# A change to a kernel

A Trainium2 kernel in raw Bass. Each change is traced through the code before it is run; then its result is given, and at the end why.

## The inputs

From the reference program:

~~~python
D_MODEL = 1024
BATCH = 1
SEQ = 512
DEPTH = 1
DEC_BATCH = 8
DEC_SEQ = 1
PAST_LEN = 1024
PAGE_SIZE = 128
MIX_WIDTH = D_MODEL
CONV_CH = MIX_WIDTH // 2
CONV_K = 31
HEAD_DIM = 64
N_HEADS = (MIX_WIDTH - CONV_CH) // HEAD_DIM
N_KV = 2
GQA_R = N_HEADS // N_KV
ROT_DIM = HEAD_DIM // 4
ROPE_THETA = 500000.0
CMP_LEN = 32
CMP_STRIDE = 16
CMP_HIDDEN = 2 * HEAD_DIM
SEL_BLOCK = 64
N_SEL = 16
WINDOW = 512
Q_BLOCK = 64
D_FF = 4 * D_MODEL
N_IN = 2 * CONV_CH + N_HEADS * HEAD_DIM + 6 * N_KV * HEAD_DIM + 3 * N_HEADS
EPS = 1e-6
NEG = -1e30
kernel_name = 'hymba_conformer_nsa_decode_step'
~~~

The reference program's inputs, by name, type and shape:

~~~text
x_prompt: float32 [1, 512, 1024]
x_sample: float32 [8, 1, 1024]
cache_k_cmp: float32 [1, 80, 128, 2, 64]
cache_v_cmp: float32 [1, 80, 128, 2, 64]
cache_k_sel: float32 [1, 80, 128, 2, 64]
cache_v_sel: float32 [1, 80, 128, 2, 64]
cache_k_win: float32 [1, 8, 512, 2, 64]
cache_v_win: float32 [1, 8, 512, 2, 64]
cache_conv: float32 [1, 8, 30, 512]
page_table: int32 [8, 8]
g_pre_mix: float32 [1, 1024]
w_in: float32 [1, 1024, 2328]
conv_w: float32 [1, 31, 512]
conv_b: float32 [1, 512]
conv_ln_g: float32 [1, 512]
conv_ln_b: float32 [1, 512]
cmp_k_w1: float32 [1, 32, 64, 128]
cmp_k_b1: float32 [1, 128]
cmp_k_w2: float32 [1, 128, 64]
cmp_k_pe: float32 [1, 32, 64]
cmp_v_w1: float32 [1, 32, 64, 128]
cmp_v_b1: float32 [1, 128]
cmp_v_w2: float32 [1, 128, 64]
cmp_v_pe: float32 [1, 32, 64]
w_out: float32 [1, 1024, 1024]
g_post_mix: float32 [1, 1024]
g_pre_ffn: float32 [1, 1024]
w_up: float32 [1, 1024, 4096]
w_down: float32 [1, 4096, 1024]
g_post_ffn: float32 [1, 1024]
~~~

## The kernel

This version passes the check below. Parts that the changes do not touch are left out, as marked.

~~~python
from contextlib import ExitStack
import numpy as np
import concourse.bass as bass
from concourse import mybir
F32 = mybir.dt.float32
F32R = mybir.dt.float32r
BF16 = mybir.dt.bfloat16
I32 = mybir.dt.int32
U32 = mybir.dt.uint32
ALU = mybir.AluOpType
ACT = mybir.ActivationFunctionType
AX = mybir.AxisListType
P = 128
D = 1024
KT = D // P
TP = 512
NS = 8
T = TP + NS
HT = T // 2
QT = TP // P
CH = 512
CT = CH // P
TAPS = 31
HD = 64
NH = 8
G = 2
R = NH // G
PAST = 1024
PAGE = 128
NPG = PAST // PAGE
WIN = 512
STRIDE = 16
NCH_S = PAST // STRIDE
NCH_P = TP // STRIDE
NBLK = PAST // 64
EPS = 1e-6
NEG = -1e30
B_KV, B_Q, B_CK, B_CV, B_OUT, B_FFN = 4, 7, 9, 10, 11, 15
N_BLOCKS = B_FFN + 32
N_Z = 18
BW = KT * 2 * P
V_GPRE, V_CB, V_LG, V_LB, V_GPOST, V_GPRE2, V_GPOST2 = 0, 8, 12, 16, 20, 28, 36
V_B1, V_CW, V_PE = 44, 46, 46 + CT * TAPS
N_VEC = V_PE + 32
C_ID, C_PERM, C_COS, C_SIN = 0, 128, 256, 256 + T
C_MASK = C_SIN + T
C_VIS = C_MASK + 128
C_VISB = C_VIS + 128
C_HM = C_VISB + 128
C_BM = C_HM + 24
C_RS = C_BM + 8
C_EB = C_RS + 64
C_OV = C_EB + 64
C_J = C_OV + 16
C_CI = C_J + 14
C_PAR = C_CI + 2
N_C = C_PAR + 2
ROPE = (1, 0, 1, 0, 1, 0, 1, 1, 1, 1)
TOKSLOT = {0: 0, 1: 1, 2: 2, 4: 3}
UNITS = [(r, g, br, i) for r in range(R) for g in range(G) for br in range(2) for i in range(QT)]
N_UNITS = len(UNITS)
def FILL(u):
    return u // 4 * 17 + u % 4 * 4
def W2E(u):
    return u + 1 + (2 if u >= 3 else 0) + (4 if u >= 7 else 0)
DV_CMAX, DV_WMAX, DV_PN, DV_SMAX, DV_P = 1, 8, 12, 23, 33
DP_PN, DP_IM1, DP_IM2, DP_PT, DP_OT = 1, 2, 3, 4, 5
TV_SUM, TV_XC = 3, 4
TV_NRM = TV_XC + CT + 1
def hymba_step(nc, A):
    ctx = ExitStack()
    with ctx:
        def psum(name):
            return ctx.enter_context(nc.psum_tensor(name, [P, 2, 512], F32))
        def sem(name):
            return ctx.enter_context(nc.semaphore(name))
        def region(*groups):
            out, most = {}, 0
            for group in groups:
                size = 0
                with ExitStack() as scope:
                    for name, shape, dt in group:
                        out[name] = scope.enter_context(nc.sbuf_tensor(name, shape, dt))
                        n = int(np.prod(shape[1:])) * (2 if dt == BF16 else 4)
                        size += -(-n // 32) * 32
                most = max(most, size)
            ctx.enter_context(nc.sbuf_tensor("space_of_" + groups[0][0][0], [P, most // 4], F32))
            return out
        def sb(name, shape, dt=F32):
            return ctx.enter_context(nc.sbuf_tensor(name, shape, dt))
        xT = sb("xT", [P, KT, T])
        wraw = [sb(f"wraw{i}", [P, BW]) for i in range(2)]
        wH = [sb(f"wH{i}", [P, BW], F32R) for i in range(2)]
        wL = [sb(f"wL{i}", [P, BW], F32R) for i in range(2)]
        vec = sb("vec", [P, N_VEC])
        ones = sb("ones", [P, 2, P])
        epsc = sb("epsc", [P, 1])
        zero = sb("zero", [P, 1])
        ident = sb("ident", [P, P])
        sq = [sb(f"sq{i}", [P, T]) for i in range(2)]
        rb = sb("rb", [P, T])
# ... lines 102 to 107 left out
        actH, actL = a["actH"], a["actL"]
# ... lines 109 to 112 left out
        base_pre = [
            ("cst", [P, N_C - C_PERM], F32), ("identb", [P, P], BF16), ("maskb", [P, P], BF16),
            ("uP", [P, CT, TAPS - 1 + TP], F32), ("uS", [P, CT, NS, TAPS], F32), ("yC", [P, CT, T], F32),
            ("qT", [P, R, T], F32), ("kz", [P, 2, G, TP], F32), ("knew", [P, 2, NS], F32),
            ("vtok", [P, 2, QT + 1, P], F32), ("gtok", [P, QT + 1, 24], F32), ("w2", [P, 2, HD], F32),
            ("biasc", [P, 2], F32), ("kcBD", [P, HD], F32), ("vcBD", [P, 2, P], F32),
            ("pt_i", [P, 12], I32), ("idx", [P, 12], U32),
        ]
        ffn = [("hH", [P, 16, T], F32R), ("hL", [P, 16, T], F32R), ("fs", [P, KT, T], F32),
               ("rl0", [P, T], F32), ("rl1", [P, T], F32), ("h20", [P, T], F32), ("h21", [P, T], F32)]
        inproj = [("sg", [P, T], F32), ("zr0", [P, T], F32), ("zr1", [P, T], F32), ("zr2", [P, T], F32),
                  ("t1", [P, T], F32), ("t2", [P, T], F32), ("kf0", [P, T], F32), ("kf1", [P, T], F32),
                  ("ktok", [P, 4, QT + 1, P], F32), ("gT", [24, T], F32),
                  ("wg", [P, KT * 24], F32), ("wgH", [P, KT * 24], F32R), ("wgL", [P, KT * 24], F32R)]
        XW = 324
        cmp_ = [("XH0", [P, KT, XW], F32R), ("XH1", [P, KT, XW], F32R),
                ("XL0", [P, KT, XW], F32R), ("XL1", [P, KT, XW], F32R),
                ("hc0", [P, 320], F32), ("hc1", [P, 320], F32)]
        attn = [("KTb0", [P, 1536], F32), ("KTb1", [P, 1536], F32), ("PT", [P, 832], F32), ("PTn", [8, 128], F32),
# ... lines 132 to 143 left out
        with ExitStack() as pre:
            for name, shape, dt in base_pre:
                out[name] = pre.enter_context(nc.sbuf_tensor(name, shape, dt))
            for group in (inproj, cmp_, attn, tail):
                with ExitStack() as scope:
                    for name, shape, dt in group:
                        out[name] = scope.enter_context(nc.sbuf_tensor(name, shape, dt))
# ... lines 151 to 154 left out
        (sg, zr0, zr1, zr2, t1, t2, kf0, kf1, ktok, gT, wg, wgH, wgL) = (out[n] for n, _, _ in inproj)
        zr, kf = [zr0, zr1, zr2], [kf0, kf1]
        XH, XL = [out["XH0"], out["XH1"]], [out["XL0"], out["XL1"]]
        hc = [out["hc0"], out["hc1"]]
        (KTb0, KTb1, PT, PTn, Ss, Sw, Pd, Sc0, pnT, im1, im2, sb0, tj, tg, gB, nw, dsm, Qc, Qpad, od,
         Pb0, Pb1, Pb2, PTb0, PTb1, Pc0, Pc1, PcT, smc, smx, sms, smr) = (out[n] for n, _, _ in attn)
        KTb, Pb, PTb, Pc = [KTb0, KTb1], [Pb0, Pb1, Pb2], [PTb0, PTb1], [Pc0, Pc1]
        ysm, ac0, ac1, mixT = (out[n] for n, _, _ in tail)
        ac = [ac0, ac1]
        hH, hL, fs, rl0, rl1, h20, h21 = (out[n] for n, _, _ in ffn)
        rl, h2 = [rl0, rl1], [h20, h21]
        def C(c0, n, p0=0, p1=P):
            return cst[p0:p1, c0 - C_PERM:c0 - C_PERM + n]
        PA, PB, PR, PS = psum("PA"), psum("PB"), psum("PR"), psum("PS")
        PZ = [PA, PB]
        s_vec, s_cst, s_x, s_misc, s_wg, s_pt, s_us = (sem(n) for n in (
            "vec_loaded", "const_loaded", "x_loaded", "w2_loaded", "wg_loaded", "pt_loaded", "us_loaded"))
        s_raw = [sem(f"block_loaded{i}") for i in range(2)]
        s_whi, s_split, s_wgs = sem("block_hi"), sem("block_split"), sem("wg_split")
        s_init, s_initd, s_idx = sem("pool_init"), sem("dve_init"), sem("idx_ready")
        s_grp = sem("group_done")
        s_gmm = sem("gates_done")
        s_sq, s_st, s_std, s_rinv = sem("squared"), sem("mean_fed"), sem("std_ready"), sem("rinv_ready")
        s_nt, s_nh, s_nl = sem("norm_tmp"), sem("norm_hi"), sem("norm_lo")
# ... lines 179 to 182 left out
        s_out = sem("stores_done")
# ... lines 184 to 194 left out
        s_cS, s_cX, s_cP, s_cT, s_cE = (sem(n) for n in ("pc_scores", "pc_exp", "pc_probs", "pc_turned", "pc_evac"))
        s_cV = sem("pc_dve")
        s_pei, s_pel, s_pec = sem("xh_zeroed"), sem("xl_zeroed"), sem("pe_col_lo")
        s_tokst = sem("tokens_stored")
        s_S, s_mx, s_ex, s_pn, s_T, s_ev, s_pv, s_oh, s_ol = (sem(n) for n in (
            "att_scores", "att_max", "att_exp", "att_norm", "att_turned", "att_evac", "att_pv", "att_ohi", "att_olo"))
        s_sm = sem("att_small")
        s_tv, s_ta, s_tp = sem("tail_dve"), sem("tail_act"), sem("tail_pe")
        s_evt = sem("tile_evacuated")
        s_res = sem("residual_step")
        s_h2, s_hh, s_hl = sem("h_squared"), sem("h_hi"), sem("h_lo")
        s_fz = sem("fs_zeroed")
        s_y = sem("y_ready")
        block = ctx.enter_context(nc.Block())
        NORMS = range(4)
        A_wblk = A["wblk"]
        @block.sync
        def _(sp):
            sp.dma_start(vec[:, :], A["vecs"]).then_inc(s_vec, 16)
            sp.dma_start(ident[:, :], A["consts"][:, 0:P]).then_inc(s_vec, 16)
            sp.dma_start(xT[:, :, :], A["x_fm"]).then_inc(s_x, 16)
            for b in range(2):
                sp.dma_start(wraw[b][:, :], A_wblk[b]).then_inc(s_raw[b], 16)
            sp.dma_start(cst[:, :], A["consts"][:, P:N_C]).then_inc(s_cst, 16)
            sp.dma_start(uS[:, :, :, :], A["us0"]).then_inc(s_us, 16)
            sp.dma_start(wg[:, :], A["wgate"]).then_inc(s_wg, 16)
            sp.dma_start(w2[:, :, :], A["w2"]).then_inc(s_misc, 16)
            with sp.Fori(0, (N_BLOCKS - 3) // 2) as i:
                for s in range(2):
                    sp.wait_ge(s_split, 2 * i + 1 + s)
                    sp.dma_start(wraw[s][:, :], A_wblk[bass.ds(2 * i + 2 + s, 1)].rearrange("o p n -> (o p) n"))\
                        .then_inc(s_raw[s], 16)
            sp.wait_ge(s_split, N_BLOCKS - 2)
            sp.dma_start(wraw[0][:, :], A_wblk[N_BLOCKS - 1]).then_inc(s_raw[0], 16)
            for k in range(KT):
                sp.wait_ge(s_y, k + 1)
                sp.dma_start(A["y_fm"][:, k, :], xT[:, k, :]).then_inc(s_out, 16)
            sp.wait_ge(s_out, 16 * (KT + 4))
            sp.wait_ge(s_tokst, 16 * 10)
            sp.wait_ge(s_kcd, 16 * 2)
        @block.gpsimd
        def _(pool):
# ... lines 237 to 244 left out
            pool.wait_ge(s_init, 8)
            def split(b, s, raw_count, free_sem=None, free_count=0):
                pool.wait_ge(s_raw[s], raw_count)
                if free_sem is not None:
                    pool.wait_ge(free_sem, free_count)
                pool.tensor_tensor(wH[s][:, :], wraw[s][:, :], zero[:, :].broadcast_to([P, BW]), ALU.add)\
                    .then_inc(s_whi, 1)
                pool.wait_ge(s_whi, b + 1)
                pool.tensor_tensor(wL[s][:, :], wraw[s][:, :], wH[s][:, :].bitcast(F32), ALU.subtract)\
                    .then_inc(s_split, 1)
            split(0, 0, 16)
            split(1, 1, 16)
            pool.wait_ge(s_pt, 16)
            pool.wait_ge(s_cst, 16)
            pool.tensor_scalar(idx[:, 0:4], pt_i[:, 0:4], 8.0, C(C_CI, 1), ALU.mult, ALU.add).then_inc(s_idx, 1)
            pool.tensor_scalar(idx[:, 4:12], pt_i[:, 4:12], 16.0, C(C_CI + 1, 1), ALU.mult, ALU.add)\
                .then_inc(s_idx, 1)
# ... lines 262 to 266 left out
            pool.wait_ge(s_wgs, 1)
            pool.tensor_tensor(wgL[:, :], wg[:, :], wgH[:, :].bitcast(F32), ALU.subtract).then_inc(s_wgs, 1)
            split(8, 0, 16 * 5, s_grp, 14)
            split(9, 1, 16 * 5, s_grp, 16)
# ... lines 271 to 292 left out
            def dec_load(i):
                kv, b = divmod(i, NS)
                pool.indirect_dma_start(rks[i % 2][:, :], None, pools_s[kv],
                                        bass.IndirectOffsetOnAxis(ap=idx[:, 4 + b:5 + b], axis=0))\
                    .then_inc(s_dec[i % 2], 16)
                pool.dma_start(rkw[i % 2][:, :], wins[kv][b]).then_inc(s_dec[i % 2], 16)
            pool.wait_ge(s_xt, FILL(7) + 5)
            dec_load(0)
            dec_load(1)
            split(11, 1, 16 * 6, s_cmm, 4)
            split(12, 0, 16 * 7, s_cmm, 8)
            for i in range(2, 2 * NS):
                if i < NS + 2:
                    pool.wait_ge(s_kt, 3 * (i - 1))
                else:
                    pool.wait_ge(s_dpv, i - NS - 1)
                dec_load(i)
            with pool.Fori(0, (N_BLOCKS - 13) // 2) as i:
                for s in (1, 0):
                    e = 1 - s
                    split(13 + 2 * i + e, s, 16 * (7 + i + e), s_grp, 20 + 4 * i + 2 * e)
        @block.scalar
        def _(act):
            def squares(norm, src, ready=None, first=0, step=1):
                for k in range(KT):
                    n = norm * KT + k
                    if n >= 2:
                        act.wait_ge(s_st, n - 1)
                    if ready is not None:
                        act.wait_ge(ready, first + step * k)
                    act.activation(sq[k % 2][:, :], src[:, k, :], ACT.Square).then_inc(s_sq, 1)
                act.wait_ge(s_st, KT * (norm + 1))
                act.activation(rb[:, :].rearrange("p (a b) -> p a b", a=2), PS[:, :, 0:HT], ACT.Sqrt,
                               bias=epsc[:, :]).then_inc(s_std, 1)
            def norm_hi(norm_split, ring):
                for k in range(KT):
                    n = norm_split * KT + k
                    act.wait_ge(s_nt, n + 1)
                    act.activation(actH[:, k, :], ring[k % 2][:, :], ACT.Copy).then_inc(s_nh, 1)
            act.wait_ge(s_x, 16)
            act.wait_ge(s_init, 8)
            squares(0, xT)
            norm_hi(0, [t1, t2])
            def tok_evac(c):
                act.wait_ge(s_tok, c + 1)
                dst = vtok[:, (c - 3) // 2] if c in (3, 5) else ktok[:, TOKSLOT[c]]
                act.activation(dst[:, 0:QT, :], PS[:, 0, :].rearrange("p (t d) -> p t d", t=QT), ACT.Copy)\
                    .then_inc(s_tokA, 1)
            def store_tok(c):
                act.wait_ge(s_tokA, c + 1)
                act.wait_ge(s_tokD, c + 1)
                src = vtok[:, (c - 3) // 2] if c in (3, 5) else ktok[:, TOKSLOT[c]]
                act.dma_start(A["p_rows"][c].rearrange("(t p) d -> p t d", p=P), src[:, 0:QT, :])\
                    .then_inc(s_kcd if c < 2 else s_tokst, 16)
                dst = A["s_rows"][c] if c < 4 else A["s_win"][c - 4][:, WIN - 1, :]
                act.dma_start(dst, src[0:NS, QT, :]).then_inc(s_tokst, 16)
            def kz_copies(bi, kfi):
                act.wait_ge(s_rope, kfi + 1)
                for g in range(G):
                    h = slice(g * HD, (g + 1) * HD)
                    act.activation(kz[h, bi, g, :], kf[kfi % 2][h, 0:TP], ACT.Copy).then_inc(s_kzc, 1)
                act.activation(knew[:, bi, :], kf[kfi % 2][:, TP:T], ACT.Copy).then_inc(s_kzc, 1)
            act.wait_ge(s_init, 8)
            for n in range(N_Z):
                if n < 8:
                    if n % 2 == 0:
                        act.wait_ge(s_grp, n + 1)
                        if n >= 2:
                            act.wait_ge(s_u, 3 * (n // 2))
                        act.activation(sg[:, :].rearrange("p (a b) -> p a b", a=2), PZ[0][:, :, 0:HT], ACT.Sigmoid)\
                            .then_inc(s_sig, 1)
                else:
                    z = n - 8
                    act.wait_ge(s_grp, n + 1)
                    if z >= 3:
                        if ROPE[z - 3]:
# ... lines 369 to 372 left out
                    act.activation(zr[z % 3][:, :].rearrange("p (a b) -> p a b", a=2), PZ[n % 2][:, :, 0:HT],
                                   ACT.Copy, scale=(HD ** -0.5 if z >= 6 else 1.0)).then_inc(s_z, 1)
                    if z == 4:
                        kz_copies(0, 1)
# ... lines 377 to 384 left out
            act.wait_ge(s_u, 3 * CT)
            act.dma_start(A["pconv"], uP[:, :, TP:TP + TAPS - 1]).then_inc(s_out, 16)
            act.dma_start(A["sconv"], uS[:, :, :, 1:TAPS]).then_inc(s_out, 16)
            for kv in range(2):
                act.dma_start(A["s_win"][kv][:, 0:WIN - 1, :], A["win_rows"][kv][:, 1:WIN, :]).then_inc(s_out, 16)
            def x_evac(f, dst, src):
                act.wait_ge(s_xt, f + 1)
                act.activation(dst, src, ACT.Copy).then_inc(s_xh, 1)
            def gelu(u):
                kv, pr = divmod(u, 4)
                n = 320 if pr == 3 else 256
                act.wait_ge(s_cmm, u + 1)
                act.wait_ge(s_bias, kv + 1)
                if u >= 2:
                    act.wait_ge(s_w2m, u - 1)
                act.activation(hc[u % 2][:, 0:n], PA[:, u % 2, 0:n], ACT.Gelu_apprx_tanh,
                               bias=biasc[:, kv:kv + 1]).then_inc(s_gelu, 1)
            for u in range(8):
                kv, pr = divmod(u, 4)
# ... lines 404 to 418 left out
            for b in range(NS):
                if b >= 2:
                    act.wait_ge(s_sc, b - 1)
                act.wait_ge(s_kt, 3 * b + 1)
                act.activation(KTb[b % 2][:, 0:512], PR[:, 0, :], ACT.Copy).then_inc(s_ktA, 1)
                act.wait_ge(s_kt, 3 * b + 3)
                act.activation(KTb[b % 2][:, 1024:1536], PS[:, 0, :], ACT.Copy).then_inc(s_ktA, 1)
            act.wait_ge(s_sc, NS + 1)
            act.activation(Ss[:, 0:PAST].rearrange("p (a b) -> p a b", a=2), PA[0:64, :, :], ACT.Copy).then_inc(s_dA, 1)
            act.activation(Sw[:, 0:WIN], PB[0:64, 0, :], ACT.Copy).then_inc(s_dA, 1)
            act.wait_ge(s_dV, DV_CMAX)
            act.activation(Sc0[:, 0:63], PB[0:64, 1, 0:63], ACT.Exp, bias=dsm[:, 0:1], accum_out=dsm[:, 1:2])\
# ... lines 431 to 437 left out
            act.wait_ge(s_dP, DP_PT)
            act.activation(PT[:, 0:512], PR[:, 0, :], ACT.Copy).then_inc(s_dA, 1)
            act.wait_ge(s_dpv, NS)
            act.activation(od[:, :].rearrange("p (a b) -> p a b", a=2), PA[0:8, :, :], ACT.Copy).then_inc(s_dA, 1)
            act.wait_ge(s_dP, DP_OT)
            for g in range(G):
# ... lines 444 to 447 left out
            for i in range(QT):
# ... lines 449 to 451 left out
                act.activation(PcT[:, :, i * P:(i + 1) * P],
                               PR[:, i % 2, 0:256].rearrange("p (a q) -> p a q", a=2), ACT.Copy).then_inc(s_cE, 1)
            for s in range(N_UNITS + 2):
                if s < N_UNITS:
# ... lines 456 to 459 left out
                    act.activation(Pb[s % 3][:, 0:(i + 1) * P], PZ[s // 2 % 2][:, s % 2, 0:(i + 1) * P], ACT.Exp,
                                   bias=smx[:, s:s + 1], accum_out=sms[:, s:s + 1]).then_inc(s_ex, 1)
                if s >= 2:
                    u = s - 2
# ... lines 464 to 469 left out
                if s >= 4 and s - 4 >= 15 and (s - 4) % 16 == 15:
                    rr = (s - 4) // 16
                    act.wait_ge(s_pv, 16 * (rr + 1))
                    act.activation(actH[:, CT + rr, 0:TP], PS[:, rr % 2, :], ACT.Copy).then_inc(s_oh, 1)
            act.wait_ge(s_pv, N_UNITS)
            act.activation(actH[:, KT - 1, 0:TP], PS[:, 1, :], ACT.Copy).then_inc(s_oh, 1)
            for t in range(CT):
                act.wait_ge(s_tv, TV_XC + t)
                if t >= 2:
                    act.wait_ge(s_tp, t)
                act.activation(sq[t % 2][:, :], yC[:, t, :], ACT.Square).then_inc(s_ta, 1)
            act.wait_ge(s_tp, 1 + CT)
            act.activation(rb[:, :].rearrange("p (a b) -> p a b", a=2), PR[:, :, 0:HT], ACT.Sqrt, bias=epsc[:, :])\
                .then_inc(s_ta, 1)
            for t in range(CT):
                act.wait_ge(s_tv, TV_NRM + t)
                if t >= 2:
                    act.wait_ge(s_tv, TV_NRM + CT + t - 2)
                act.activation(ac[t % 2][:, :], yC[:, t, :], ACT.Silu, scale=vec[:, V_LG + t:V_LG + t + 1],
                               bias=vec[:, V_LB + t:V_LB + t + 1]).then_inc(s_ta, 1)
                act.wait_ge(s_ta, CT + 2 + 2 * t)
                act.activation(actH[:, t, :], ac[t % 2][:, :], ACT.Copy).then_inc(s_ta, 1)
            squares(1, mixT, s_evt, 1)
            squares(2, xT, s_res, 2, 2)
            norm_hi(1, [ac0, ac1])
            with act.Fori(0, 2) as fh:
                with act.Fori(0, 4) as j:
                    for c in range(4):
                        f = 16 * fh + 4 * j + c
                        act.wait_ge(s_evt, 8 + 24 * fh + 4 * j + c + 1)
                        act.wait_ge(s_hl, f + 1)
                        act.activation(h2[c % 2][:, :], rl[c % 2][:, :], ACT.Square).then_inc(s_h2, 1)
                        act.wait_ge(s_h2, f + 1)
                        act.activation(hH[:, bass.ds(4 * j + c, 1), :].rearrange("p o t -> p (o t)"),
                                       h2[c % 2][:, :], ACT.Copy).then_inc(s_hh, 1)
            squares(3, fs, s_evt, 8 + 48 - 8 + 1)
        @block.vector
        def _(dve):
            def chain(ins, sm, n):
                ins.then_inc(sm, 1)
                dve.wait_ge(sm, n)
            def rinv(norm):
                dve.wait_ge(s_std, norm + 1)
                dve.reciprocal(rb[:, :], rb[:, :]).then_inc(s_rinv, 1)
                dve.wait_ge(s_rinv, norm + 1)
            def norm_apply(norm_split, g0, ring):
                for k in range(KT + 1):
                    if k < KT:
                        n = norm_split * KT + k
                        if k >= 2:
                            dve.wait_ge(s_nl, n - 1)
                        dve.scalar_tensor_tensor(out=ring[k % 2][:, :], in0=xT[:, k, :],
                                                 scalar=vec[:, g0 + k:g0 + k + 1], in1=rb[:, :],
                                                 op0=ALU.mult, op1=ALU.mult).then_inc(s_nt, 1)
                    if k >= 1:
                        n = norm_split * KT + k - 1
                        dve.wait_ge(s_nh, n + 1)
                        dve.tensor_tensor(actL[:, k - 1, :], ring[(k - 1) % 2][:, :],
                                          actH[:, k - 1, :].bitcast(F32), ALU.subtract).then_inc(s_nl, 1)
            dve.wait_ge(s_vec, 32)
            rinv(0)
# ... lines 531 to 539 left out
            def conv(t, n):
                for _ in range(n):
# ... lines 542 to 546 left out
                    for hf in range(2):
# ... lines 548 to 551 left out
                        else:
                            dve.wait_ge(s_tap, last[t, hf])
                            ins = dve.scalar_tensor_tensor(out=dst, in0=src, scalar=w, in1=dst, op0=ALU.mult,
                                                           op1=ALU.add)
                        ins.then_inc(s_tap, 1)
                        steps[0] += 1
                        last[t, hf] = steps[0]
            nrope = [0]
            def rope(z):
# ... lines 561 to 563 left out
                if j >= 1:
                    dve.wait_ge(s_rope, j)
                dve.tensor_tensor(t1[:, :], zr[z % 3][:, :], C(C_COS, T), ALU.mult).then_inc(s_t1, 1)
                dve.wait_ge(s_rot, j + 1)
                dve.tensor_tensor(t2[:, :].rearrange("p (a b) -> p a b", a=2), PR[:, :, 0:HT],
                                  C(C_SIN, T).rearrange("p (a b) -> p a b", a=2), ALU.mult).then_inc(s_rot2, 1)
                dve.wait_ge(s_t1, j + 1)
                dve.wait_ge(s_rot2, j + 1)
# ... lines 572 to 575 left out
                else:
                    dst = qT[:, j - 3, :]
                dve.tensor_tensor(dst, t1[:, :], t2[:, :], ALU.add).then_inc(s_rope, 1)
            def tok_evac_s(c):
                dve.wait_ge(s_tok, c + 1)
                dst = vtok[0:NS, (c - 3) // 2] if c in (3, 5) else ktok[0:NS, TOKSLOT[c]]
                dve.tensor_copy(dst[:, QT, :], PS[0:NS, 1, 0:P]).then_inc(s_tokD, 1)
            for n in range(N_Z + 2):
                if n < 8:
                    if n % 2 == 1:
                        t = n // 2
                        dve.wait_ge(s_grp, n + 1)
                        dve.wait_ge(s_sig, t + 1)
                        dve.tensor_tensor(uP[:, t, TAPS - 1:TAPS - 1 + HT], PB[:, 0, 0:HT], sg[:, 0:HT], ALU.mult)\
# ... lines 590 to 677 left out
            def v(ins):
                ins.then_inc(s_dV, 1)
                nv[0] += 1
                dve.wait_ge(s_dV, nv[0])
# ... lines 682 to 741 left out
            nc_ = [0]
            def cv(ins):
                ins.then_inc(s_cV, 1)
                nc_[0] += 1
                dve.wait_ge(s_cV, nc_[0])
# ... lines 747 to 768 left out
            for s in range(N_UNITS + 1):
# ... lines 770 to 774 left out
                if s >= 1:
# ... lines 776 to 779 left out
                    dve.wait_ge(s_sm, 2 * u + 1)
                    dve.reciprocal(smr[:, u:u + 1], sms[:, u:u + 1]).then_inc(s_sm, 1)
                    dve.wait_ge(s_sm, 2 * u + 2)
                    gc = 8 * (1 + br) + g * R + r
                    dve.tensor_scalar(Pb[u % 3][:, 0:(i + 1) * P], Pb[u % 3][:, 0:(i + 1) * P], smr[:, u:u + 1],
                                      gtok[:, i, gc:gc + 1], ALU.mult, ALU.mult).then_inc(s_pn, 1)
                if s >= 4 and s - 4 >= 15 and (s - 4) % 16 == 15:
                    rr = (s - 4) // 16
                    dve.wait_ge(s_oh, rr + 1)
                    dve.tensor_tensor(actL[:, CT + rr, 0:TP], PS[:, rr % 2, :], actH[:, CT + rr, 0:TP].bitcast(F32),
                                      ALU.subtract).then_inc(s_ol, 1)
            dve.wait_ge(s_oh, R)
            dve.tensor_tensor(actL[:, KT - 1, 0:TP], PS[:, 1, :], actH[:, KT - 1, 0:TP].bitcast(F32), ALU.subtract)\
                .then_inc(s_ol, 1)
            tv = [0]
            def tvi(ins, wait=True):
                ins.then_inc(s_tv, 1)
                tv[0] += 1
                if wait:
                    dve.wait_ge(s_tv, tv[0])
# ... lines 800 to 806 left out
            for t in range(CT):
                y3 = yC[:, t, :].rearrange("p (a b) -> p a b", a=2)
                tvi(dve.tensor_tensor(y3, y3, PS[:, :, 0:HT], ALU.subtract), wait=False)
            assert tv[0] == TV_XC - 1 + CT
            dve.wait_ge(s_ta, CT + 1)
            tvi(dve.reciprocal(rb[:, :], rb[:, :]))
            for t in range(CT):
                tvi(dve.tensor_tensor(yC[:, t, :], yC[:, t, :], rb[:, :], ALU.mult), wait=False)
            assert tv[0] == TV_NRM - 1 + CT
            for t in range(CT):
                dve.wait_ge(s_ta, CT + 1 + 2 * (t + 1))
                tvi(dve.tensor_tensor(actL[:, t, :], ac[t % 2][:, :], actH[:, t, :].bitcast(F32), ALU.subtract),
                    wait=False)
            dve.wait_ge(s_tv, tv[0])
            def evac(k, dst):
                dve.wait_ge(s_grp, N_Z + k + 1)
                dve.tensor_copy(dst.rearrange("p (a b) -> p a b", a=2), PZ[k % 2][:, :, 0:HT]).then_inc(s_evt, 1)
            for k in range(KT):
                evac(k, mixT[:, k, :])
            def residual(i, src, g0):
                for k in range(KT):
                    dve.scalar_tensor_tensor(out=src[:, k, :], in0=src[:, k, :], scalar=vec[:, g0 + k:g0 + k + 1],
                                             in1=rb[:, :], op0=ALU.mult, op1=ALU.mult).then_inc(s_res, 1)
                    dve.wait_ge(s_res, 2 * KT + k + 1 if i else 2 * k + 1)
                    ins = dve.tensor_tensor(xT[:, k, :], xT[:, k, :], src[:, k, :], ALU.add)
                    ins.then_inc(s_y if i else s_res, 1)
            dve.wait_ge(s_evt, KT)
            rinv(1)
            residual(0, mixT, V_GPOST)
            dve.wait_ge(s_res, 2 * KT)
            rinv(2)
            norm_apply(1, V_GPRE2, [ac0, ac1])
            dve.wait_ge(s_nl, 2 * KT)
            dve.wait_ge(s_out, 16 * 4)
            for hf in range(2):
                dve.memset(fs[:, 4 * hf:4 * hf + 4, :], 0.0).then_inc(s_hl, 1)
            dve.wait_ge(s_hl, 2)
            GB = 26
            with dve.Fori(0, 2) as fh:
                with dve.Fori(0, 4) as j:
                    for c in range(4):
                        dve.wait_ge(s_grp, GB + 32 * fh + 4 * j + c + 1)
                        dve.tensor_scalar(rl[c % 2][:, :].rearrange("p (a b) -> p a b", a=2), PZ[c % 2][:, :, 0:HT],
                                          0.0, None, ALU.max).then_inc(s_evt, 1)
                        dve.wait_ge(s_hh, 16 * fh + 4 * j + c + 1)
                        dve.tensor_tensor(hL[:, bass.ds(4 * j + c, 1), :].rearrange("p o t -> p (o t)"),
                                          h2[c % 2][:, :],
                                          hH[:, bass.ds(4 * j + c, 1), :].rearrange("p o t -> p (o t)").bitcast(F32),
                                          ALU.subtract).then_inc(s_hl, 1)
                with dve.Fori(0, 4) as mp:
                    dve.wait_ge(s_evt, 24 * fh + 24)
                    for c in range(2):
                        dve.wait_ge(s_grp, GB + 32 * fh + 16 + 4 * mp + 2 + c + 1)
                        f3 = fs[:, bass.ds(2 * mp + c, 1), :].rearrange("p o (a b) -> p (o a) b", a=2)
                        dve.tensor_tensor(f3, f3, PZ[c % 2][:, :, 0:HT], ALU.add).then_inc(s_evt, 1)
            dve.wait_ge(s_evt, 8 + 48)
            rinv(3)
            residual(1, fs, V_GPOST2)
        @block.tensor
        def _(pe):
            def feed_mean(norm, ready_sem, ready0, o, dst, tiles):
                for k in range(tiles):
                    pe.wait_ge(ready_sem, ready0 + k + 1)
                    for hf in range(2):
                        mm = pe.matmul(dst[:, hf, 0:HT], ones[:, o, :], sq[k % 2][:, hf * HT:(hf + 1) * HT],
                                       start=(k == 0), stop=(k == tiles - 1))
                    mm.then_inc(s_tp if norm is None else s_st, 1)
            def group(s, c, pz, src_h, src_l, k0=0, first=True, last=True, nk=KT):
                for hf in range(2):
                    cols = slice(hf * HT, (hf + 1) * HT)
                    for k in range(nk):
                        w = slice(k * 2 * P + c * P, k * 2 * P + (c + 1) * P)
                        for i, (W_, X_) in enumerate(((wH, src_h), (wH, src_l), (wL, src_h))):
                            mm = pe.matmul(pz[:, hf, 0:HT], W_[s][:, w], X_[:, k0 + k, cols],
                                           start=(first and k == 0 and i == 0),
                                           stop=(last and k == nk - 1 and i == 2))
                mm.then_inc(s_grp, 1)
            pe.wait_ge(s_init, 8)
            feed_mean(0, s_sq, 0, 0, PS, KT)
            def rot(z, j):
                pe.wait_ge(s_z, z + 1)
                if j == 0:
                    pe.wait_ge(s_cst, 16)
                else:
                    pe.wait_ge(s_rot2, j)
                for hf in range(2):
                    mm = pe.matmul(PR[:, hf, 0:HT], C(C_PERM, P), zr[z % 3][:, hf * HT:(hf + 1) * HT],
                                   start=True, stop=True)
                mm.then_inc(s_rot, 1)
            def turn_tok(c):
# ... lines 897 to 906 left out
                for t in range(QT):
                    pe.transpose(PS[:, 0, t * P:(t + 1) * P], src[:, t * P:(t + 1) * P], ident[:, :])
                pe.transpose(PS[0:NS, 1, 0:P], src[:, TP:T], ident[:, :]).then_inc(s_tok, 1)
            pe.wait_ge(s_vec, 32)
            pe.wait_ge(s_rinv, 1)
            pe.wait_ge(s_nl, KT)
            for n in range(N_Z):
                b, c = divmod(n, 2)
                pe.wait_ge(s_split, b + 1)
                if 2 <= n < 10:
                    if n % 2 == 0:
# ... lines 918 to 968 left out
            def cmp_mm(u):
                kv, pr = divmod(u, 4)
                N = (258, 256, 256, 320)[pr]
# ... lines 972 to 1035 left out
            def key_scores(b):
                pe.wait_ge(s_ktA, 2 * b + 2)
                pe.wait_ge(s_ktD, b + 1)
                if b == 0:
                    pe.wait_ge(s_q, 6)
                    pe.wait_ge(s_w2e, W2E(7))
                q = Qpad[:, b * 64:(b + 1) * 64]
                f, l = b == 0, b == NS - 1
                pe.matmul(PA[0:64, 0, :], q, KTb[b % 2][:, 0:512], start=f, stop=l)
                pe.matmul(PA[0:64, 1, :], q, KTb[b % 2][:, 512:1024], start=f, stop=l)
                pe.matmul(PB[0:64, 0, :], q, KTb[b % 2][:, 1024:1536], start=f, stop=l)
                pe.matmul(PB[0:64, 1, 0:64], q, kcS[:, b * 64:(b + 1) * 64], start=f, stop=l).then_inc(s_sc, 1)
# ... lines 1048 to 1093 left out
            def pc_scores(i):
                for r in range(R):
                    mm = pe.matmul(PZ[i // 2][:, i % 2, r * 64:(r + 1) * 64], qT[:, r, i * P:(i + 1) * P], kcBD[:, :],
                                   start=True, stop=True)
                mm.then_inc(s_cS, 1)
            def pc_turn(i):
                pe.wait_ge(s_cV, 9 * i + 9)
                if i >= 2:
                    pe.wait_ge(s_cE, i - 1)
                for rp in range(2):
                    mm = pe.transpose(PR[:, i % 2, rp * P:(rp + 1) * P], Pc[i % 2][:, rp * P:(rp + 1) * P], ident[:, :])
                mm.then_inc(s_cT, 1)
# ... lines 1106 to 1151 left out
            feed_mean(None, s_ta, 0, 1, PR, CT)
            pe.wait_ge(s_tv, TV_NRM - 1 + 2 * CT)
            pe.wait_ge(s_ex, N_UNITS)
            for k in range(KT):
                b = B_OUT + k // 2
                pe.wait_ge(s_split, b + 1)
                if k >= 2:
                    pe.wait_ge(s_evt, k - 1)
                group(b % 2, k % 2, PZ[k % 2], actH, actL)
            feed_mean(1, s_sq, KT, 0, PS, KT)
            pe.wait_ge(s_std, 2)
            feed_mean(2, s_sq, 2 * KT, 0, PS, KT)
            pe.wait_ge(s_nl, 2 * KT)
            pe.wait_ge(s_evt, KT)
            with pe.Fori(0, 2) as fh:
                with pe.Fori(0, 4) as j:
                    for q in range(2):
                        s = (B_FFN + q) % 2
                        pe.wait_ge(s_split, B_FFN + 16 * fh + 2 * j + q + 1)
                        for c in range(2):
                            pe.wait_ge(s_evt, 24 * fh + 4 * j + 2 * q + c + 7)
                            group(s, c, PZ[c], actH, actL)
                with pe.Fori(0, 4) as mp:
                    pe.wait_ge(s_hl, 16 * fh + 18)
                    for q in range(2):
                        s = (B_FFN + q) % 2
                        pe.wait_ge(s_split, B_FFN + 16 * fh + 8 + 2 * mp + q + 1)
                        for c in range(2):
                            if q == 0:
                                pe.wait_ge(s_evt, 24 * fh + 16 + 2 * mp + c + 7)
                            group(s, c, PZ[c], hH, hL, q * KT, q == 0, q == 1)
            feed_mean(3, s_sq, 3 * KT, 0, PS, KT)
def kernel(**inputs):
    import concourse.bacc as bacc
    from concourse.bass_utils import run_bass_kernel_spmd
    x = {n: np.asarray(v) for n, v in inputs.items()}
    f32 = np.float32
    def tiles(w):
        return w.reshape(-1, P, w.shape[-1]).transpose(1, 0, 2)
    def fm(v):
        return v.reshape(-1, P).T
    def chunks(n):
        return x[n].reshape(-1, STRIDE, G, HD).transpose(0, 2, 1, 3).reshape(-1, STRIDE * P)
# ... lines 1195 to 1209 left out
    for fh in range(2):
# ... lines 1211 to 1243 left out
    def rows(m):
        return np.concatenate([m, np.zeros((P - m.shape[0], m.shape[1]))], 0).astype(f32)
    same = (r64[:, None] // 4 == r64[None, :] // 4)
    consts = np.concatenate(
        [np.eye(P), perm, cos, sin, mask, vis, np.where(vis, 0, NEG),
         rows(r64[:, None] % 8 == np.arange(24)[None, :] % 8), rows(r64[:, None] // 8 == np.arange(8)[None, :]),
         rows(same), rows(np.arange(8)[:, None] == r64[None, :] // 8), rows(ov),
         rows(np.tile(np.arange(1, 15), (64, 1))), np.stack([p % 8, p % 16, p // 8 % 2 == 0, p // 8 % 2 == 1], 1)], 1).astype(f32)
# ... lines 1252 to 1258 left out
    ins = {"wblk": wblk, "wgate": wgate, "vecs": vecs, "consts": consts, "x_fm": tiles(xs.T), "us0": us0,
           "w2": np.stack([x["cmp_k_w2"][0], x["cmp_v_w2"][0]], 1), "pt_rep": pt_rep,
           "pool_kc": chunks("cache_k_cmp"), "pool_vc": chunks("cache_v_cmp"),
           "pool_ks": x["cache_k_sel"].reshape(-1, 1024), "pool_vs": x["cache_v_sel"].reshape(-1, 1024),
           "cwk": x["cache_k_win"].reshape(NS, WIN, P), "cwv": x["cache_v_win"].reshape(NS, WIN, P)}
# ... lines 1264 to 1272 left out
    for name, v in ins.items():
        v = np.ascontiguousarray(v)
        arrays[name + "_dram"] = v
        A[name] = nc.dram_tensor(name + "_dram", v.shape, mybir.dt.from_np(v.dtype), kind="ExternalInput").ap()
    for name, shape in outs.items():
        A[name] = nc.dram_tensor(name + "_dram", shape, F32, kind="ExternalOutput").ap()
# ... lines 1279 to 1293 left out
~~~

## The check

Each version is built for the chip and then run in the instruction-level simulator with its race detector on. The run must end, and the outputs must be finite and agree with the reference within bounds. A version can fail by a data race, a semaphore race, a deadlock, NaN or inf, wrong values, a read of memory that it has not written, or a refusal by the build. The simulator fills memory that was never written with NaN and refuses most reads of bytes that still belong to an earlier tile. The race detector takes semaphore waits and drains, with what follows from them, as order. Queue order serves between TensorE's matmuls and transposes, except in the row-tile case below; on another engine it does not order a compute instruction's write after an earlier compute instruction's read, whatever the distance. It also counts as data races, when nothing orders them, two engines on one PSUM bank and 32-partition quadrant, reads included; two matmuls from different row tiles of one tiling mode into one bank and quadrant; and two Pool instructions in which different Q7 cores both read or both write the same 16 partitions, the cores being counted from each operand's start partition. A wait on an engine's compute instruction covers its earlier compute instructions. Most reads of SBUF or PSUM bytes last written under another tensor's name are refused, padding included.

## Change 1, to the kernel above

~~~diff
--- before.py
+++ after.py
@@ -119,6 +119,7 @@
             ("pt_i", [P, 12], I32), ("idx", [P, 12], U32),
         ]
         ffn = [("hH", [P, 16, T], F32R), ("hL", [P, 16, T], F32R), ("fs", [P, KT, T], F32),
+               ("r2", [P, T], F32), ("r4", [P, T], F32),
                ("rl0", [P, T], F32), ("rl1", [P, T], F32), ("h20", [P, T], F32), ("h21", [P, T], F32)]
         inproj = [("sg", [P, T], F32), ("zr0", [P, T], F32), ("zr1", [P, T], F32), ("zr2", [P, T], F32),
                   ("t1", [P, T], F32), ("t2", [P, T], F32), ("kf0", [P, T], F32), ("kf1", [P, T], F32),
@@ -161,7 +162,7 @@
         KTb, Pb, PTb, Pc = [KTb0, KTb1], [Pb0, Pb1, Pb2], [PTb0, PTb1], [Pc0, Pc1]
         ysm, ac0, ac1, mixT = (out[n] for n, _, _ in tail)
         ac = [ac0, ac1]
-        hH, hL, fs, rl0, rl1, h20, h21 = (out[n] for n, _, _ in ffn)
+        hH, hL, fs, r2, r4, rl0, rl1, h20, h21 = (out[n] for n, _, _ in ffn)
         rl, h2 = [rl0, rl1], [h20, h21]
         def C(c0, n, p0=0, p1=P):
             return cst[p0:p1, c0 - C_PERM:c0 - C_PERM + n]
@@ -201,7 +202,8 @@
         s_sm = sem("att_small")
         s_tv, s_ta, s_tp = sem("tail_dve"), sem("tail_act"), sem("tail_pe")
         s_evt = sem("tile_evacuated")
-        s_res = sem("residual_step")
+        s_scaled, s_res = sem("branch_scaled"), sem("residual_added")
+        s_r = sem("mlp_scale_step")
         s_h2, s_hh, s_hl = sem("h_squared"), sem("h_hi"), sem("h_lo")
         s_fz = sem("fs_zeroed")
         s_y = sem("y_ready")
@@ -307,10 +309,20 @@
                 else:
                     pool.wait_ge(s_dpv, i - NS - 1)
                 dec_load(i)
-            with pool.Fori(0, (N_BLOCKS - 13) // 2) as i:
+            split(13, 1, 16 * 7, s_grp, 20)
+            split(14, 0, 16 * 8, s_grp, 22)
+            split(15, 1, 16 * 8, s_grp, 24)
+            for k in range(KT):
+                pool.wait_ge(s_scaled, k + 1)
+                pool.tensor_tensor(xT[:, k, :], xT[:, k, :], mixT[:, k, :], ALU.add).then_inc(s_res, 1)
+            split(16, 0, 16 * 9, s_grp, 26)
+            with pool.Fori(2, (N_BLOCKS - 13) // 2) as i:
                 for s in (1, 0):
                     e = 1 - s
                     split(13 + 2 * i + e, s, 16 * (7 + i + e), s_grp, 20 + 4 * i + 2 * e)
+            for k in range(KT):
+                pool.wait_ge(s_scaled, KT + k + 1)
+                pool.tensor_tensor(xT[:, k, :], xT[:, k, :], fs[:, k, :], ALU.add).then_inc(s_y, 1)
         @block.scalar
         def _(act):
             def squares(norm, src, ready=None, first=0, step=1):
@@ -321,6 +333,8 @@
                     if ready is not None:
                         act.wait_ge(ready, first + step * k)
                     act.activation(sq[k % 2][:, :], src[:, k, :], ACT.Square).then_inc(s_sq, 1)
+                root(norm)
+            def root(norm):
                 act.wait_ge(s_st, KT * (norm + 1))
                 act.activation(rb[:, :].rearrange("p (a b) -> p a b", a=2), PS[:, :, 0:HT], ACT.Sqrt,
                                bias=epsc[:, :]).then_inc(s_std, 1)
@@ -489,9 +503,17 @@
                                bias=vec[:, V_LB + t:V_LB + t + 1]).then_inc(s_ta, 1)
                 act.wait_ge(s_ta, CT + 2 + 2 * t)
                 act.activation(actH[:, t, :], ac[t % 2][:, :], ACT.Copy).then_inc(s_ta, 1)
-            squares(1, mixT, s_evt, 1)
-            squares(2, xT, s_res, 2, 2)
-            norm_hi(1, [ac0, ac1])
+            for k in range(KT):
+                act.wait_ge(s_grp, N_Z + k + 1)
+                act.wait_ge(s_st, KT + k - 1)
+                act.activation(sq[k % 2][:, :].rearrange("p (a b) -> p a b", a=2), PZ[k % 2][:, :, 0:HT], ACT.Square)\
+                    .then_inc(s_sq, 1)
+            root(1)
+            for k in range(KT):
+                act.wait_ge(s_res, k + 1)
+                act.activation(actH[:, k, :], xT[:, k, :], ACT.Copy, scale=vec[:, V_GPRE2 + k:V_GPRE2 + k + 1])\
+                    .then_inc(s_nh, 1)
+            squares(2, xT)
             with act.Fori(0, 2) as fh:
                 with act.Fori(0, 4) as j:
                     for c in range(4):
@@ -502,7 +524,13 @@
                         act.wait_ge(s_h2, f + 1)
                         act.activation(hH[:, bass.ds(4 * j + c, 1), :].rearrange("p o t -> p (o t)"),
                                        h2[c % 2][:, :], ACT.Copy).then_inc(s_hh, 1)
-            squares(3, fs, s_evt, 8 + 48 - 8 + 1)
+            for k in range(KT):
+                act.wait_ge(s_evt, 8 + 48 - 8 + k + 1)
+                if k >= 2:
+                    act.wait_ge(s_st, 3 * KT + k - 1)
+                act.activation(sq[k % 2][:, :], fs[:, k, :], ACT.Square).then_inc(s_sq, 1)
+            act.wait_ge(s_r, 3)
+            act.activation(rb[:, :], rb[:, :], ACT.Sqrt, bias=epsc[:, :]).then_inc(s_std, 1)
         @block.vector
         def _(dve):
             def chain(ins, sm, n):
@@ -818,29 +846,34 @@
                 tvi(dve.tensor_tensor(actL[:, t, :], ac[t % 2][:, :], actH[:, t, :].bitcast(F32), ALU.subtract),
                     wait=False)
             dve.wait_ge(s_tv, tv[0])
-            def evac(k, dst):
+            for k in range(KT):
                 dve.wait_ge(s_grp, N_Z + k + 1)
-                dve.tensor_copy(dst.rearrange("p (a b) -> p a b", a=2), PZ[k % 2][:, :, 0:HT]).then_inc(s_evt, 1)
-            for k in range(KT):
-                evac(k, mixT[:, k, :])
-            def residual(i, src, g0):
-                for k in range(KT):
-                    dve.scalar_tensor_tensor(out=src[:, k, :], in0=src[:, k, :], scalar=vec[:, g0 + k:g0 + k + 1],
-                                             in1=rb[:, :], op0=ALU.mult, op1=ALU.mult).then_inc(s_res, 1)
-                    dve.wait_ge(s_res, 2 * KT + k + 1 if i else 2 * k + 1)
-                    ins = dve.tensor_tensor(xT[:, k, :], xT[:, k, :], src[:, k, :], ALU.add)
-                    ins.then_inc(s_y if i else s_res, 1)
+                dve.wait_ge(s_sq, KT + k + 1)
+                dve.tensor_scalar(mixT[:, k, :].rearrange("p (a b) -> p a b", a=2), PZ[k % 2][:, :, 0:HT],
+                                  vec[:, V_GPOST + k:V_GPOST + k + 1], None, ALU.mult).then_inc(s_evt, 1)
             dve.wait_ge(s_evt, KT)
             rinv(1)
-            residual(0, mixT, V_GPOST)
-            dve.wait_ge(s_res, 2 * KT)
-            rinv(2)
-            norm_apply(1, V_GPRE2, [ac0, ac1])
+            for k in range(KT + 1):
+                if k < KT:
+                    dve.tensor_tensor(mixT[:, k, :], mixT[:, k, :], rb[:, :], ALU.mult).then_inc(s_scaled, 1)
+                if k >= 1:
+                    dve.wait_ge(s_nh, KT + k)
+                    dve.scalar_tensor_tensor(out=actL[:, k - 1, :], in0=xT[:, k - 1, :],
+                                             scalar=vec[:, V_GPRE2 + k - 1:V_GPRE2 + k],
+                                             in1=actH[:, k - 1, :].bitcast(F32), op0=ALU.mult, op1=ALU.subtract)\
+                        .then_inc(s_nl, 1)
+            dve.wait_ge(s_out, 16 * 4)
             dve.wait_ge(s_nl, 2 * KT)
-            dve.wait_ge(s_out, 16 * 4)
             for hf in range(2):
                 dve.memset(fs[:, 4 * hf:4 * hf + 4, :], 0.0).then_inc(s_hl, 1)
             dve.wait_ge(s_hl, 2)
+            dve.wait_ge(s_std, 3)
+            dve.tensor_tensor(r4[:, :], rb[:, :], rb[:, :], ALU.mult).then_inc(s_r, 1)
+            dve.wait_ge(s_r, 1)
+            dve.reciprocal(r2[:, :], r4[:, :]).then_inc(s_r, 1)
+            dve.wait_ge(s_r, 2)
+            dve.tensor_tensor(r4[:, :], r2[:, :], r2[:, :], ALU.mult).then_inc(s_rinv, 1)
+            dve.wait_ge(s_rinv, 3)
             GB = 26
             with dve.Fori(0, 2) as fh:
                 with dve.Fori(0, 4) as j:
@@ -860,10 +893,23 @@
                         f3 = fs[:, bass.ds(2 * mp + c, 1), :].rearrange("p o (a b) -> p (o a) b", a=2)
                         dve.tensor_tensor(f3, f3, PZ[c % 2][:, :, 0:HT], ALU.add).then_inc(s_evt, 1)
             dve.wait_ge(s_evt, 8 + 48)
+            dve.wait_ge(s_st, 4 * KT)
+            dve.tensor_tensor(rb[:, :].rearrange("p (a b) -> p a b", a=2), PS[:, :, 0:HT],
+                              r4[:, :].rearrange("p (a b) -> p a b", a=2), ALU.mult).then_inc(s_r, 1)
             rinv(3)
-            residual(1, fs, V_GPOST2)
+            dve.tensor_tensor(rb[:, :], rb[:, :], r2[:, :], ALU.mult).then_inc(s_r, 1)
+            dve.wait_ge(s_r, 4)
+            for k in range(KT):
+                dve.scalar_tensor_tensor(out=fs[:, k, :], in0=fs[:, k, :], scalar=vec[:, V_GPOST2 + k:V_GPOST2 + k + 1],
+                                         in1=rb[:, :], op0=ALU.mult, op1=ALU.mult).then_inc(s_scaled, 1)
         @block.tensor
         def _(pe):
+            def feed_tile(n):
+                pe.wait_ge(s_sq, n + 1)
+                for hf in range(2):
+                    mm = pe.matmul(PS[:, hf, 0:HT], ones[:, 0, :], sq[n % 2][:, hf * HT:(hf + 1) * HT],
+                                   start=(n % KT == 0), stop=(n % KT == KT - 1))
+                mm.then_inc(s_st, 1)
             def feed_mean(norm, ready_sem, ready0, o, dst, tiles):
                 for k in range(tiles):
                     pe.wait_ge(ready_sem, ready0 + k + 1)
@@ -880,6 +926,15 @@
                             mm = pe.matmul(pz[:, hf, 0:HT], W_[s][:, w], X_[:, k0 + k, cols],
                                            start=(first and k == 0 and i == 0),
                                            stop=(last and k == nk - 1 and i == 2))
+                mm.then_inc(s_grp, 1)
+            def first_group(s, pz):
+                for k in range(KT):
+                    pe.wait_ge(s_nl, KT + k + 1)
+                    for i, (W_, X_) in enumerate(((wH, actH), (wH, actL), (wL, actH))):
+                        for hf in range(2):
+                            mm = pe.matmul(pz[:, hf, 0:HT], W_[s][:, k * 2 * P:k * 2 * P + P],
+                                           X_[:, k, hf * HT:(hf + 1) * HT],
+                                           start=(k == 0 and i == 0), stop=(k == KT - 1 and i == 2))
                 mm.then_inc(s_grp, 1)
             pe.wait_ge(s_init, 8)
             feed_mean(0, s_sq, 0, 0, PS, KT)
@@ -1158,29 +1213,40 @@
                 if k >= 2:
                     pe.wait_ge(s_evt, k - 1)
                 group(b % 2, k % 2, PZ[k % 2], actH, actL)
-            feed_mean(1, s_sq, KT, 0, PS, KT)
-            pe.wait_ge(s_std, 2)
-            feed_mean(2, s_sq, 2 * KT, 0, PS, KT)
-            pe.wait_ge(s_nl, 2 * KT)
+                if k >= 1:
+                    feed_tile(KT + k - 1)
+            feed_tile(2 * KT - 1)
             pe.wait_ge(s_evt, KT)
-            with pe.Fori(0, 2) as fh:
-                with pe.Fori(0, 4) as j:
+            for fh in range(2):
+                for q in range(2):
+                    pe.wait_ge(s_split, B_FFN + 16 * fh + q + 1)
+                    for c in range(2):
+                        pe.wait_ge(s_evt, 24 * fh + 2 * q + c + 7)
+                        if fh == 0 and q == 0 and c == 0:
+                            first_group(B_FFN % 2, PZ[0])
+                        else:
+                            group((B_FFN + q) % 2, c, PZ[c], actH, actL)
+                if fh == 0:
+                    for k in range(KT):
+                        feed_tile(2 * KT + k)
+                with pe.Fori(1, 4) as j:
                     for q in range(2):
-                        s = (B_FFN + q) % 2
                         pe.wait_ge(s_split, B_FFN + 16 * fh + 2 * j + q + 1)
                         for c in range(2):
                             pe.wait_ge(s_evt, 24 * fh + 4 * j + 2 * q + c + 7)
-                            group(s, c, PZ[c], actH, actL)
+                            group((B_FFN + q) % 2, c, PZ[c], actH, actL)
                 with pe.Fori(0, 4) as mp:
-                    pe.wait_ge(s_hl, 16 * fh + 18)
                     for q in range(2):
                         s = (B_FFN + q) % 2
                         pe.wait_ge(s_split, B_FFN + 16 * fh + 8 + 2 * mp + q + 1)
+                        pe.wait_ge(s_hl, 16 * fh + 8 * q + 10)
                         for c in range(2):
                             if q == 0:
                                 pe.wait_ge(s_evt, 24 * fh + 16 + 2 * mp + c + 7)
                             group(s, c, PZ[c], hH, hL, q * KT, q == 0, q == 1)
-            feed_mean(3, s_sq, 3 * KT, 0, PS, KT)
+            pe.wait_ge(s_rinv, 3)
+            for k in range(KT):
+                feed_tile(3 * KT + k)
 def kernel(**inputs):
     import concourse.bacc as bacc
     from concourse.bass_utils import run_bass_kernel_spmd
~~~

### Trace

1. The hunks in order.
- `ffn` gains `r2` and `r4`, [P, T] F32, before `rl0`, and the unpacking follows.
- `s_res` is split into `s_scaled` and `s_res`; `s_r` is new.
- Pool: splits 13 to 16 are unrolled, the loop starts at 2, and Pool does both residual adds on `xT`.
- ACT: `root` is factored out. Norm 1 squares straight from `PZ`, `actH` comes from unnormalised `xT` times `V_GPRE2`, then `squares(2, xT)`. Norm 3's root works on `rb`.
- DVE: `mixT` evacuation applies `V_GPOST`; `actL` is rebuilt; `r2` and `r4` are made before the MLP loop; the ending changes.
- PE: `feed_tile` and `first_group` are added, feeds are interleaved, the `j = 0` trip is peeled, and the `s_hl` wait moves.

2. Space and overlay. The `ffn` bytes are hH 33280, hL 33280, fs 16640, r2 and r4 4160, rl and h2 8320: 95680. On the other side, `base_pre` sums to 52608, and `cmp_` alone adds 4 x 10368 + 2 x 1280 = 44032, giving 96640. If the two share one space (that line is left out), the largest group does not grow. `r2` and `r4` are both written before use: `r4` by the product, then `r2` by the reciprocal.

3. Is the algebra right? Without the pre-norm factor, h is scaled by rms squared, so fs is too. `rb` after root(2) is rms, `r4` becomes rb squared, `r2` its reciprocal, then `r4 = r2*r2`. The end forms PS*r4, sqrt with eps, reciprocal, times r2. That is the normalised branch, so the formula closes.

4. Pool splits. The old loop at i=0 gave split(13,1,112,20) and split(14,0,128,22); i=1 gave (15,1,128,24) and (16,0,144,26). The unrolled lines match. The loop at i=2 starts at block 17 and at i=16 ends with 46. The residual waits for `s_scaled` k+1, and split 16 follows it. PE needs split 16 only at `q = 1`, so this placement makes no cycle by itself.

5. Norm 1. At k=0 ACT waits for `s_grp` 19 and `s_st` 7; at k=2 for `s_st` 9, the feed that read `sq[0]`; at k=7 for `s_st` 14. Do ACT and DVE meet on a `PZ` bank? DVE waits for `s_sq` KT+k+1, so it reads after ACT, and PE's group k+2 waits for `s_evt` k+1. After group k PE feeds tile KT+k-1, whose square needs only group k-1. The last feed brings `s_st` to 16, root(1) raises `s_std` to 2, and `rinv(1)` proceeds.

6. Residual chain. DVE scales `mixT[0]`, `s_scaled` 1; Pool adds, `s_res` 1; ACT writes `actH[0]`, `s_nh` 9; DVE's k=1 trip waits for `s_nh` KT+1 = 9 and writes `actL[0]`, `s_nl` 9. `first_group` waits for `s_nl` KT+1 = 9. At the end, `s_nl` is 16. The old `actH` readers are finished, since ACT has waited for `s_grp` 26. The two `hf` halves in `first_group` sit in separate banks, each with its own start at k=0, i=0. The `fs` memset, which may overlay `mixT`, comes after `s_nl` 16, hence after Pool's reads.

7. Is the removed `pe.wait_ge(s_std, 2)` missed? `feed_tile(16)` waits for `s_sq` 17, raised by a Square after root(1) on ACT; a wait on an engine's compute instruction covers its earlier compute instructions. That orders the `PS` overwrite behind root(1)'s read.

8. Operands. ACT's Copy takes a [P,1] pointer scale, which the Trainium skill allows as a per-partition operand of ACTIVATE. Pool's adds touch SBUF only. DVE's new PSUM instructions have one PSUM tensor each.

9. Who lets the first MLP groups finish? PE has `s_evt` = 8 after the output projection. In the peeled trip, fh=0, the wait is `pe.wait_ge(s_evt, 24 * fh + 2 * q + c + 7)`:
- q=0, c=0: 7, met; `first_group` runs.
- q=0, c=1: 8, met; the group runs.
- q=1, c=0: 9, which needs a ninth increment.
The increments printed are eight from the `mixT` evacuation, then those of the MLP loop. The final `dve.wait_ge(s_evt, 8 + 48)` agrees: 2 x (16 + 8) = 48, so no others exist. The ninth is therefore the first `rl` evacuation in DVE's `Fori`.

10. Can DVE reach that evacuation? After the memsets it executes `dve.wait_ge(s_std, 3)` and then `dve.wait_ge(s_rinv, 3)`, both ahead of `with dve.Fori(0, 2) as fh`. The third `s_std` comes from root(2), called at the end of `squares(2, xT)`, and it waits for `s_st` KT*3 = 24. `s_st` stands at 16 when the projection ends. Even ACT's Square for k=2, n=18, waits for `s_st` 17, so ACT stops with `s_sq` at 18.

11. Who raises `s_st` from 16? Only `feed_tile(2 * KT + k)`, under `if fh == 0:` after the whole `for q in range(2)` loop. That loop is stuck at q=1, c=0 on `s_evt` 9. PE waits for DVE, DVE for ACT's root, ACT for PE's feeds: a cycle. PE issues in program order past a blocked semaphore wait only never; the feeds sit behind it in the same stream. No other engine increments any of the three semaphores, so no schedule escapes.

12. The remaining places, briefly. The `s_hl` wait becomes 16*fh + 8*q + 10: at q=0 2 + 8 tiles, at q=1 18, right for the halves of `hL`. At the end `s_r` reaches 3, ACT roots `rb`, `s_std` 4, `rinv(3)`, then `s_r` 4; Pool's last adds follow `s_scaled` 9 to 16. These counts close but are never reached.

13. Weighing. No earlier fault stands out in the projection or residual. The cycle over `s_evt` 9, `s_std` 3 and `s_st` 17/24 is certain on every schedule. The forecast is a hang at the start of the MLP, with PE at its third group.

Verdict before the run: it deadlocks (chance of passing: 2 in 100).

### Result

The version deadlocked.

~~~text
DeadlockException: Deadlock detected!
simulate(): machine quiescent with 51 timeline(s) still parked — deadlock:
  core 0 I-1171: parked on SemWait { wait: SyncWait { sync_type: semaphore, id: 118, ant_name: Some("mean_fed"), wait_mode: sem_ge_imm, wait_value: Some(17), wait_reg: None }, receive_overhead_ns: 8 }
  core 0 I-2860: parked on SemWait { wait: SyncWait { sync_type: semaphore, id: 119, ant_name: Some("std_ready"), wait_mode: sem_ge_imm, wait_value: Some(3), wait_reg: None }, receive_overhead_ns: 7 }
[cut]
~~~

## Trying a fix

Steps 9 to 11 already found this. I-1171 waits for `mean_fed` 17, which is ACT's Square for n=18; I-2860 waits for `std_ready` 3, which is DVE before its MLP loop. The PE line is cut. A repair must feed norm 2 before PE needs `s_evt` 9.

~~~diff
--- before.py
+++ after.py
@@ -1227,7 +1227,7 @@
                         else:
                             group((B_FFN + q) % 2, c, PZ[c], actH, actL)
-                if fh == 0:
-                    for k in range(KT):
-                        feed_tile(2 * KT + k)
+                    if fh == 0 and q == 0:
+                        for k in range(KT):
+                            feed_tile(2 * KT + k)
                 with pe.Fori(1, 4) as j:
                     for q in range(2):
~~~

After the two q=0 groups PE feeds tiles 16 to 23, which need only ACT's squares. `s_st` reaches 24, `s_std` 3 and `s_rinv` 3, and DVE raises `s_evt` to 9. PE instruction and semaphore totals stay the same, as does the space. The overwrite of `PS` still follows root(1) through `s_sq` 17. What remains is a fault hidden in the MLP or the ending, or in the unnormalised branch's values; their counts close on paper. Chance of passing: 84 in 100.

The patched version passed the check.

The pass confirms that the feeds moved ahead of PE's `s_evt` 9 end the hang, and that the counts and values after it hold in the check; the patched version was not run on a chip. It cures the fault and gives up no part of the change. "A repair must feed norm 2 before PE needs `s_evt` 9" is too strict: with DVE's `s_std` 3 block also moved behind its MLP loop, feeds before PE needs `s_evt` 10 would do by the code (not run).

## Why change 1 failed

The deciding rule comes from the code: each engine's stream halts at an unmet wait, so a cycle forms when each missing increment lies behind another such wait. Before the change PE fed norm 2 ahead of its MLP loop, so no feed of norm 2 stood behind an `rl` evacuation.

A chip would hang too: the Trainium skill's page on debugging hangs names unsatisfiable semaphore waits as a cause.

The trace in hindsight. The verdict was right, and steps 9 to 11 decided it. The printed waits match step 10.

Step 5 is false in "whose square needs only group k-1": that Square also has `act.wait_ge(s_st, KT + k - 1)`, so the tile fed after group k needs `s_st` KT+k-2 as well. Earlier feeds supply it, so nothing follows.

Step 2's overlay rested on a left-out line. The patched version's pass settles, for the check, the doubts on space, the algebra, norm 1, the residual chain and the `s_hl` counts, whose lines it keeps.

To carry over. When a scale is deferred so that matmuls can start before a norm's statistic, list for each engine the waits that stand before the statistic's feeds and before its consumer, and check that the feeds do not sit behind an evacuation which itself sits behind the statistic.
